# A change to a kernel

A Trainium2 kernel in raw Bass. Each change is traced through the code before it is run; then its result is given, and at the end why.

## The inputs

From the reference program:

~~~python
D_MODEL = 1024
BATCH = 1
SEQ = 256
DEPTH = 1
RET_HEADS = 8
RET_HEAD_DIM = 128
RET_WIDTH = RET_HEADS * RET_HEAD_DIM
RET_CHUNK = 128
ROPE_BASE = 10000.0
GN_EPS = 1e-5
POOL_WINDOWS = (2, 4, 8, 16)
POOL_GROUPS = len(POOL_WINDOWS)
POOL_WIDTH = D_MODEL
POOL_GROUP = POOL_WIDTH // POOL_GROUPS
N_BRANCHES = 2
IN_WIDTH = 4 * RET_WIDTH + POOL_WIDTH + N_BRANCHES * D_MODEL
N_EXPERTS = 32
TOP_K = 4
D_FF = D_MODEL
SWIGLU_ALPHA = 1.702
SWIGLU_LIMIT = 7.0
EXPERT_BLOCK = 128
PLE_DIM = 256
RMS_EPS = 1e-6
kernel_name = "hybrid_retention_pool_moe_block"
_drawn_inputs = setup_inputs
def setup_inputs(seed: int = 0) -> dict:
    key = jax.random.key(seed)
    ks = jax.random.split(key, 24)
    f32 = jnp.float32
    nrm = lambda k, shape, scale: jax.random.normal(k, shape, f32) * scale
    L = DEPTH
    return {
        "x": nrm(ks[0], (BATCH, SEQ, D_MODEL), 1.0),
        "p": nrm(ks[1], (DEPTH, BATCH, SEQ, PLE_DIM), 1.0),
        "positions": jnp.broadcast_to(jnp.arange(SEQ, dtype=jnp.int32)[None], (BATCH, SEQ)),
        "g_mix_norm": 1.0 + nrm(ks[2], (L, D_MODEL), 0.05),
        "w_in": nrm(ks[3], (L, D_MODEL, IN_WIDTH), D_MODEL ** -0.5),
        "g_ret_norm": 1.0 + nrm(ks[4], (L, RET_WIDTH), 0.05),
        "w_pool": nrm(ks[5], (L, POOL_GROUPS, POOL_GROUP, POOL_GROUP), POOL_GROUP ** -0.5),
        "pool_scale": 1.0 + nrm(ks[6], (L, POOL_WIDTH), 0.05),
        "w_branch": nrm(ks[7], (L, N_BRANCHES, RET_WIDTH, D_MODEL), RET_WIDTH ** -0.5),
        "w_out": nrm(ks[8], (L, D_MODEL, D_MODEL), D_MODEL ** -0.5),
        "g_ffn_norm": 1.0 + nrm(ks[9], (L, D_MODEL), 0.05),
        "w_router": nrm(ks[10], (L, D_MODEL, N_EXPERTS), D_MODEL ** -0.5),
        "b_router": nrm(ks[11], (L, N_EXPERTS), 0.01),
        "w_gate_up": nrm(ks[12], (L, N_EXPERTS, D_MODEL, 2 * D_FF), D_MODEL ** -0.5),
        "b_gate_up": nrm(ks[13], (L, N_EXPERTS, 2 * D_FF), 0.01),
        "w_down": nrm(ks[14], (L, N_EXPERTS, D_FF, D_MODEL), D_FF ** -0.5),
        "b_down": nrm(ks[15], (L, N_EXPERTS, D_MODEL), 0.01),
        "g_ple_norm": 1.0 + nrm(ks[16], (L, D_MODEL), 0.05),
        "w_ple_gate": nrm(ks[17], (L, D_MODEL, D_MODEL), D_MODEL ** -0.5),
        "w_ple_proj": nrm(ks[18], (L, PLE_DIM, D_MODEL), PLE_DIM ** -0.5),
        "g_final": 1.0 + nrm(ks[19], (D_MODEL,), 0.05),
    }
def setup_inputs(seed=0):
    import zlib
    import numpy as np
    out = dict(_drawn_inputs(seed))
    spreads = {}
    factors = {'b_gate_up': 8.0, 'b_down': 8.0, 'g_ple_norm': 7.371}
    for name, (base, spread) in spreads.items():
        noise = np.random.default_rng([zlib.crc32(name.encode()), seed]).standard_normal(out[name].shape)
        drawn = base * np.exp(spread * noise) if base else spread * noise
        out[name] = __import__('jax').numpy.asarray(drawn.astype(out[name].dtype))
    for name, factor in factors.items():
        out[name] = (out[name] * factor).astype(out[name].dtype)
    return out
~~~

## The kernel

This version passes the check below. Parts that the changes do not touch are left out, as marked.

~~~python
from contextlib import ExitStack
import concourse.bass as bass
from concourse import mybir
F32 = mybir.dt.float32
F32R = mybir.dt.float32r
I32 = mybir.dt.int32
ALU = mybir.AluOpType
ACT = mybir.ActivationFunctionType
AX = mybir.AxisListType
P = 128
SEQ, D = 256, 1024
TILES = SEQ // P
KD = D // P
HEADS = 8
N_EXPERTS, TOP_K = 32, 4
# ... lines 16 to 24 left out
SLOTS, SLOT = 12, 2048
N = 512
COLUMN_BLOCKS = [0, 1, 2, 3, 4, 5, 8, 9, 6, 7, 10, 11, 12, 13]
POOL_AFTER = 12
MIXER_SLOTS = 6
POOL_CHUNK = 2 * POOL_AFTER
BRANCH, OUT = len(COLUMN_BLOCKS), len(COLUMN_BLOCKS) + 4
MIXER_BLOCKS = OUT + 2
MIXER_CHUNKS = 2 * MIXER_BLOCKS + 1
PARTS = 4
# ... lines 35 to 50 stand in the diff
def ahead(block):
    return min(PARTS * (block + 1) + PIECES, PARTS * MIXER_BLOCKS)
IDENT, INVF = 0, P
EARLY = INVF + 64
TRI = EARLY
ONES = TRI + P
# ... lines 57 to 61 left out
POOLM = EYE + N_EXPERTS
# ... lines 63 to 67 left out
        self.gathered = sem(tag + "_gathered")
        self.hg_ready = sem(tag + "_hg_ready")
        self.sel_ready = sem(tag + "_sel_ready")
        self.gate_ready = sem(tag + "_gate_ready")
        self.up_read = sem(tag + "_up_read")
# ... lines 73 to 75 left out
        self.actT_ready = sem(tag + "_actT_ready")
        self.os_ready = sem(tag + "_os_ready")
        self.sw_ready = sem(tag + "_sw_ready")
        self.swt_done = sem(tag + "_swt_done")
        self.st_ready = sem(tag + "_st_ready")
        self.scattered = sem(tag + "_scattered")
        self.acc_done = sem(tag + "_acc_done")
        self.chunk_used = sem(tag + "_chunk_used")
        self.pair_done = sem(tag + "_pair_done")
        self.order = sem(tag + "_order")
        self.loaded = [sem(f"{tag}_loaded{i}") for i in range(BIGS)]
class Count:
    def __init__(self):
        self.n, self.base = 0, 0
    def enter(self, turns_before, per_turn):
        self.start, self.per_turn, self.before = self.n, per_turn, self.n
        self.base, self.n = turns_before * per_turn, self.n
# ... lines 93 to 97 left out
def build(nc, t):
    ctx = ExitStack()
    with ctx:
        def sem(name):
            return ctx.enter_context(nc.semaphore(name))
        def sb(name, shape, over=None, before=0):
            views = []
            if over:
                with ExitStack() as freed:
                    if before:
                        freed.enter_context(nc.sbuf_tensor(name + "_before", [P, before], F32))
# ... lines 109 to 115 stand in the diff
        hT, over_hT = sb("hT", transposed, (("over_hT", transposed),))
        B = [sb(f"B{i}", [P, 2048], ((f"over_B{i}", transposed),)) for i in range(9)]
        over_B2, over_B3, over_B4, over_B5 = (B[i][1] for i in (2, 3, 4, 5))
        B = [buffers[0] for buffers in B]
# ... lines 120 to 129 left out
        ps = ctx.enter_context(nc.psum_tensor("ps", [P, 8, N], F32))
        ident = const[:, IDENT:IDENT + P]
        tri = const[:, TRI:TRI + P]
        ones = const[:, ONES:ONES + P]
# ... lines 134 to 160 left out
        gate, up, sig = B[0][:, D:2 * D], B[1][:, 0:D], B[1][:, D:2 * D]
# ... lines 162 to 164 left out
        actT = B[2][:, 0:D].rearrange("p (k s) -> p k s", k=KD)
        slot_rows = B[2][:, D:2 * D]
        scatterT = B[3][:, 0:SEQ]
        onehot, weighted = (B[3][:, i:i + SEQ].rearrange("p (t s) -> p t s", t=TILES) for i in (256, 512))
        p_in = B[3][:, 768:1280].rearrange("p (t n) -> p t n", t=TILES)
        pT = B[3][:, 1280:1792].rearrange("p (c s) -> p c s", c=2)
        EP = N_EXPERTS + 2
        at = [0]
# ... lines 173 to 175 left out
        combT = piece(SEQ)[0:N_EXPERTS, :]
        rank = piece(TILES * EP).rearrange("p (t e) -> p t e", t=TILES)
        comb = piece(TILES * EP).rearrange("p (t e) -> p t e", t=TILES)
# ... lines 179 to 181 left out
        mask = piece(TILES * N_EXPERTS).rearrange("p (t e) -> p t e", t=TILES)
# ... lines 183 to 185 left out
        count_f = piece(N_EXPERTS)[0:1, :]
# ... lines 187 to 193 left out
        ple = rows(B[7])
        b_down = B[8][0:N_EXPERTS, 0:D]
# ... lines 196 to 206 left out
        vec_order = sem("vec_order")
        extra_loaded = [sem(f"extra_loaded{i}") for i in range(EXTRAS)]
        mixer_loaded = [sem(f"mixer_loaded{i}") for i in range(MIXER_SLOTS)]
        hi_ready, lo_ready = sem("hi_ready"), sem("lo_ready")
# ... lines 211 to 216 left out
        hT_first, logitT_psum, logitT_ready = map(sem, ("hT_first", "logitT_psum", "logitT_ready"))
# ... lines 218 to 228 left out
        mask_ready, comb_ready, route_psum, route_ready = map(sem, ("mask_ready", "comb_ready", "route_psum", "route_ready"))
        bias_psum, bias_read, ple_read = map(sem, ("bias_psum", "bias_read", "ple_read"))
        pT_psum, pT_ready, ple_psum = sem("pT_psum"), sem("pT_ready"), sem("ple_psum")
        gate_sig, out_ready = sem("gate_sig"), sem("out_ready")
        first = ExpertSemaphores(sem, "first")
        more = ExpertSemaphores(sem, "more")
        used, loaded = first.chunk_used, first.loaded
        fine_loaded = mixer_loaded + [sem(f"fine_loaded{i}") for i in range(MIXER_SLOTS, SLOTS)]
        block = ctx.enter_context(nc.Block())
        def two_banks(b):
# ... lines 239 to 245 stand in the diff
            dve_blocks = [0, 1, 2, 3, 8, 9]
            if j in dve_blocks:
# ... lines 248 to 310 stand in the diff
            with eng.If(top_count > BLOCK):
                if before:
                    eng.wait_ge(*before)
                with eng.Fori(0, N_EXPERTS) as e:
                    for half in range(2):
                        low = (1 + 2 * half) * BLOCK
                        n_tokens = eng.value_load(counts[0:1, bass.ds(e, 1)], min_val=0, max_val=SEQ)
                        with eng.If(n_tokens > low):
                            body(2 * e + half, e, low)
                            eng.sem_inc(left_body[name], 1)
# ... lines 321 to 326 left out
        def _(sp):
# ... lines 328 to 357 left out
            for half in range(2):
                for n in range(2):
                    load(chunk, w_out[:, 4 * half:4 * half + 4, n * N:(n + 1) * N], 4)
                    chunk += 1
# ... lines 362 to 389 stand in the diff
            sp.wait_ge(piece_used, PARTS * (BRANCH + 3))
            load_fine(12)
# ... lines 392 to 431 stand in the diff
                    sp.sem_inc(more.loaded[s], 32)
            sp.wait_ge(route_ready, 1)
            more_pairs("sp", sp, body, skipped, before=(used, ALL_USED))
            w_gate = t["w_ple_gate"][0].rearrange("(k p) n -> p k n", p=P)
# ... lines 436 to 444 stand in the diff
                sp.dma_start(t["y"][0, i * P:(i + 1) * P, :], result[:, i, :]).then_inc(stored, 16)
            sp.wait_ge(stored, 16 * TILES)
        @block.tensor
        def _(pe):
            def mm(out, lhsT, rhs, start, stop):
                return pe.matmul(out, lhsT, rhs, start=start, stop=stop, skip_group_check=True)
            def transpose_bank(src, bank, j, done):
# ... lines 452 to 456 left out
                last.then_inc(done, 1)
            def transpose16(src, done, free=None):
                for j in range(KD // 2):
                    if free:
                        semaphore, value, per_bank = free
                        pe.wait_ge(semaphore, value + per_bank * j)
# ... lines 463 to 475 stand in the diff
                    if ready:
                        pe.wait_ge(*ready(part))
                    pe.wait_ge(lo_ready, PARTS * block + part + 1)
                    products(PARTS * block + part, part, 0, parts, n_bank)
                    products(PARTS * block + part, part, 1, parts, n_bank).then_inc(piece_used, 1)
            def project_by_tile(block, parts, n_bank, first_done):
                for part in range(PARTS):
                    pe.wait_ge(lo_ready, PARTS * block + part + 1)
                    last = products(PARTS * block + part, part, 0, parts, n_bank)
                last.then_inc(first_done, 1)
                for part in range(PARTS):
                    products(PARTS * block + part, part, 1, parts, n_bank).then_inc(piece_used, 1)
            def up_bias(s, pair, banks=range(4)):
                pe.wait_ge(s.sel_ready, pair + 1)
                for n in banks:
                    mm(ps[:, n, :], sel[0:2 * N_EXPERTS, :], bias_all[:, n * N:(n + 1) * N], True, False)
# ... lines 492 to 641 left out
            def gather(s, pair):
# ... lines 643 to 650 left out
                last.then_inc(s.gathered, 1)
            def both(s, pair, weights, lhsT, c, width, bank, frees):
                for n in range(width // N):
                    for h in range(2):
                        last = mm(ps[h * BLOCK:(h + 1) * BLOCK, bank + n, :], lhsT[:, c, h * BLOCK:(h + 1) * BLOCK],
                                  weights(s, pair, h, c)[:, n * N:(n + 1) * N], width == D and c == 0, c == KD - 1)
# ... lines 657 to 771 stand in the diff
                pe.wait_ge(first.acc_done, 4 * PAIRS)
# ... lines 773 to 785 stand in the diff
            pe.wait_ge(x_ready, 2 * TILES + 4)
# ... lines 787 to 791 left out
        def _(pool):
            own = [0]
            def step(ins):
                own[0] += 1
                ins.then_inc(mean_square, 1)
                pool.wait_ge(mean_square, own[0])
# ... lines 798 to 813 left out
        def _(act_eng):
            e = act_eng
            e.dma_start(const[:, 0:EARLY], t["const"][:, 0:EARLY]).then_inc(early_loaded, 16)
            split = [0]
            def split_hi(end):
                for p in range(split[0], end):
                    if p % 2 == 0:
# ... lines 821 to 827 stand in the diff
                    if c % 2 == 0:
                        e.wait_ge(psum, n + c // 2 + 1)
                    nc.scalar.activation(parts[0][:, c, :], ps[:, bank + c // 2, (c % 2) * SEQ:(c % 2 + 1) * SEQ], ACT.Copy,
                                         scale=vecs[:, g + c:g + c + 1]).then_inc(done, 1)
# ... lines 832 to 925 left out
            def sigmoid(s, pair):
                e.wait_ge(s.gate_ready, pair + 1)
                nc.scalar.activation(sig, gate, ACT.Sigmoid, scale=ALPHA).then_inc(s.sig_ready, 1)
# ... lines 929 to 956 stand in the diff
                read_actT(more, j)
                read_down(more, j)
                e.wait_ge(more.pair_done, j + 1)
# ... lines 960 to 963 left out
            e.wait_ge(used, ALL_USED)
# ... lines 965 to 999 left out
        def _(dve):
# ... lines 1001 to 1003 left out
            def step(ins, s=None):
                s = s or order[0]
                c = counts_of.setdefault(id(s), Count())
                ins.then_inc(s, 1)
                c.n += 1
                dve.wait_ge(s, c.value())
            def own(s):
                return counts_of.setdefault(id(s), Count())
# ... lines 1012 to 1018 left out
            def post(ins, s):
                counts_of.setdefault(id(s), Count()).n += 1
                ins.then_inc(s, 1)
            split = [0]
# ... lines 1023 to 1030 stand in the diff
                    if c % 2 == 0:
                        dve.wait_ge(high, n + c + 2)
                    post(ve.scalar_tensor_tensor(parts[1][:, c, :], ps[:, bank + c // 2, (c % 2) * SEQ:(c % 2 + 1) * SEQ],
# ... lines 1034 to 1100 left out
            def select_bias(s, experts):
                for h, e in enumerate(experts):
                    (step if h else post)(ve.tensor_scalar(sel[0:2 * N_EXPERTS, h * BLOCK:(h + 1) * BLOCK], ones[0:2 * N_EXPERTS, 0:BLOCK],
                                                           const[0:2 * N_EXPERTS, bass.ds(e + EYE, 1)], None, ALU.mult),
                                          s.sel_ready if h else order[0])
# ... lines 1106 to 1182 left out
            def softmax():
                dve.wait_ge(exp_ready, TILES)
                step(ve.tensor_tensor(expo, expo, mask, ALU.mult))
                step(ve.tensor_reduce(tot, expo, AX.X, ALU.add))
                step(ve.reciprocal(tot, tot))
# ... lines 1188 to 1195 stand in the diff
            def make_onehot(s, experts, lows=(0, 0)):
                for h, (e, low) in enumerate(zip(experts, lows)):
                    for i in range(TILES):
                        last = h == 1 and i == TILES - 1
                        (step if last else post)(ve.tensor_scalar(onehot[:, i, h * BLOCK:(h + 1) * BLOCK],
                                                                  const[:, IOTA + low:IOTA + low + BLOCK],
                                                                  rank[:, i, bass.ds(e, 1)], None, ALU.is_equal),
                                                 s.onehot_ready if last else order[0])
            def make_weighted(s, experts, lows=(0, 0)):
                for h, (e, low) in enumerate(zip(experts, lows)):
                    for i in range(TILES):
                        last = h == 1 and i == TILES - 1
                        step(ve.tensor_scalar(weighted[:, i, h * BLOCK:(h + 1) * BLOCK],
                                              const[:, IOTA + low:IOTA + low + BLOCK],
                                              rank[:, i, bass.ds(e, 1)], comb[:, i, bass.ds(e, 1)],
                                              ALU.is_equal, ALU.mult), s.sw_ready if last else None)
            def read_gather(s, pair):
                dve.wait_ge(s.gathered, pair + 1)
                for b in range(2):
# ... lines 1215 to 1221 stand in the diff
                step(ve.scalar_tensor_tensor(up, up, 1.0, gate, ALU.add, ALU.mult))
                dve.wait_ge(s.sig_ready, pair + 1)
                for half in range(2):
                    columns = slice(half * N, (half + 1) * N)
# ... lines 1226 to 1285 stand in the diff
                for s, n in more_turn.items():
                    own(s).n, own(s).base = 0, j * n
# ... lines 1288 to 1295 left out
                dve.sem_inc(more.pair_done, 1)
# ... lines 1297 to 1349 left out
        at = POOLM + 3 * P * i
# ... lines 1351 to 1367 left out
~~~

## The check

Each version is built for the chip and then run in the instruction-level simulator with its race detector on. The run must end, and the outputs must be finite and agree with the reference within bounds. A version can fail by a data race, a semaphore race, a deadlock, NaN or inf, wrong values, a read of memory that it has not written, or a refusal by the build. The simulator fills memory that was never written with NaN and refuses most reads of bytes that still belong to an earlier tile. The race detector takes semaphore waits and drains, with what follows from them, as order. Queue order serves between TensorE's matmuls and transposes, except in the row-tile case below; on another engine it does not order a compute instruction's write after an earlier compute instruction's read, whatever the distance. It also counts as data races, when nothing orders them, two engines on one PSUM bank and 32-partition quadrant, reads included; two matmuls from different row tiles of one tiling mode into one bank and quadrant; and two Pool instructions in which different Q7 cores both read or both write the same 16 partitions, the cores being counted from each operand's start partition. A wait on an engine's compute instruction covers its earlier compute instructions. Most reads of SBUF or PSUM bytes last written under another tensor's name are refused, padding included.

## Change 1, to the kernel above

~~~diff
--- before.py
+++ after.py
@@ -35,16 +35,17 @@
 PIECE = 2 * N
 PIECES = 6
 PAIRS = N_EXPERTS // 2
-EMBED_PAIR, REST_PAIR = PAIRS // 4, PAIRS // 2
 BIG = 2 * SLOT
-FINE_UP, FINE = 2 * KD, 3 * KD
-BIG_UP, PER_PAIR = KD, KD + KD // 2
+FINE = 2 * KD
+BIG_UP, PER_TURN = KD, KD + KD // 2
 RING = (0, 1, 2, 4, 5, 3)
 BIGS = len(RING)
 FINE_RING = (0, 1, 2, 3, 4, 5, 8, 9, 10, 11, 6, 7)
-EXTRAS = 6
-ALL_USED = FINE + (PAIRS - 1) * PER_PAIR
+EXTRAS = FINE - SLOTS
+ALL_USED = FINE + (PAIRS - 1) * PER_TURN + KD // 2
+EMBED_TURN, ROUTE_TURN, BIAS_TURN = 5, 8, 11
 PLE_BLOCK = MIXER_BLOCKS
+PLE_RAW = (10, 11, 6, 7)
 def chunk_of(piece):
     c = piece // 2
     return c + (c >= POOL_CHUNK)
@@ -109,7 +110,8 @@
                     for n, part in over:
                         views.append(freed.enter_context(nc.sbuf_tensor(n, part, F32R)))
             return [ctx.enter_context(nc.sbuf_tensor(name, shape, F32))] + views
-        ring, w_split = sb("ring", [P, SLOTS, SLOT], (("w_split", [P, PIECES, 2, PIECE]),), MIXER_SLOTS * SLOT)
+        pieces = [P, PIECES, 2, PIECE]
+        ring, w_tail, w_split = sb("ring", [P, SLOTS, SLOT], (("w_tail", pieces), ("w_split", pieces)))
         x, = sb("x", [P, TILES, D])
         transposed = [P, KD, SEQ]
         xn, over_xn = sb("xn", [P, TILES, D], (("over_xn", transposed),))
@@ -239,7 +241,7 @@
             return ps[:, b:b + 2, :].rearrange("p b n -> p (b n)")
         def bank_cols(b, n=KD):
             return ps[:, b, :].rearrange("p (k s) -> p k s", k=n)
-        SUM_BANKS = (6, 7, 4, 5)
+        SUM_BANKS = (4, 5, 6, 7)
         def across(ap, n):
             return ap.unsqueeze(2).to_broadcast([P, ap.shape[1], n])
         def block_read(j):
@@ -248,63 +250,61 @@
                 return read_dve, 2 * (dve_blocks.index(j) + 1)
             act_blocks = [4, 5, 6, 7, 10, 11, 12, 13]
             return read_act, 2 * (act_blocks.index(j) + 1)
-        extra_places = (B[2][:, :], B[1][:, :], hT[:, :, :].rearrange("p k s -> p (k s)"), B[5][:, :], B[7][:, :], B[6][:, :])
+        extra_places = (B[2][:, :], B[7][:, :], B[6][:, :], B[1][:, :])
         def is_fine(s, pair):
             return s is first and isinstance(pair, int) and pair == 0
-        def fine_unit(f):
-            if f < SLOTS:
-                return FINE_RING[f]
-            return FINE_RING[f - SLOTS] if f >= SLOTS + EXTRAS else None
+        def is_last_down(s, pair):
+            return s is first and isinstance(pair, int) and pair == PAIRS - 1
         def fine_slot(f):
-            return extra_places[f - SLOTS] if fine_unit(f) is None else ring[:, fine_unit(f), :]
+            return extra_places[f - SLOTS] if f >= SLOTS else ring[:, FINE_RING[f], :]
         def fine_signal(f):
-            return extra_loaded[f - SLOTS] if fine_unit(f) is None else fine_loaded[fine_unit(f)]
+            return extra_loaded[f - SLOTS] if f >= SLOTS else fine_loaded[FINE_RING[f]]
         def big_slot(q):
             at = RING[q % BIGS]
             return ring[:, 2 * at:2 * at + 2, :].rearrange("p a n -> p (a n)")
+        def down_chunk(s, pair, h, c):
+            return (0 if is_last_down(s, pair) else BIG_UP) + 2 * (c // 4) + h
         def up_weights(s, pair, h, c):
             if is_fine(s, pair):
                 return fine_slot(2 * c + h)
             return big_slot(2 * (c // 2) + h)[:, (c % 2) * SLOT:(c % 2 + 1) * SLOT]
         def down_weights(s, pair, h, c):
-            if is_fine(s, pair):
-                return fine_slot(FINE_UP + 2 * (c // 2) + h)[:, (c % 2) * D:(c % 2 + 1) * D]
-            return big_slot(BIG_UP + 2 * (c // 4) + h)[:, (c % 4) * D:(c % 4 + 1) * D]
-        def blocks_of(s, pair, down):
-            if is_fine(s, pair):
-                return 2 if down else 1
-            return 4 if down else 2
-        def used_after(s, pair, down):
-            if is_fine(s, pair):
-                return FINE if down else FINE_UP
-            done = PER_PAIR if down else BIG_UP
-            return PER_PAIR * pair + done + (FINE - PER_PAIR if s is first else 0)
+            return big_slot(down_chunk(s, pair, h, c))[:, (c % 4) * D:(c % 4 + 1) * D]
+        def used_up(s, pair):
+            if s is more:
+                return PER_TURN * pair + BIG_UP
+            return FINE if is_fine(s, pair) else PER_TURN * pair + FINE - PER_TURN + BIG_UP
+        def used_down(s, pair):
+            if s is more:
+                return PER_TURN * pair + PER_TURN
+            return ALL_USED if is_last_down(s, pair) else PER_TURN * pair + PER_TURN + FINE
         def piece_of(p):
-            at = p // 2 - 2 * PLE_BLOCK if p >= PARTS * PLE_BLOCK else chunk_of(p) % MIXER_SLOTS
+            at = PLE_RAW[p // 2 - 2 * PLE_BLOCK] if p >= PARTS * PLE_BLOCK else chunk_of(p) % MIXER_SLOTS
             return ring[:, at, (p % 2) * PIECE:(p % 2 + 1) * PIECE]
+        def split_of(p):
+            if p >= PARTS * PLE_BLOCK:
+                return w_tail[:, (p - PARTS * PLE_BLOCK) % PIECES, :, :]
+            return w_split[:, p % PIECES, :, :]
         def piece_loaded(eng, p):
             if p >= PARTS * PLE_BLOCK:
-                at = p // 2 - 2 * PLE_BLOCK
-                eng.wait_ge(mixer_loaded[at], 16 * (turns_before(at) + 2))
+                eng.wait_ge(fine_loaded[PLE_RAW[p // 2 - 2 * PLE_BLOCK]], 32)
             else:
                 c = chunk_of(p)
                 eng.wait_ge(mixer_loaded[c % MIXER_SLOTS], 16 * (c // MIXER_SLOTS + 1))
         def turns_before(unit):
             return len(range(unit, MIXER_CHUNKS, MIXER_SLOTS)) if unit < MIXER_SLOTS else 0
         def fine_ready(eng, f):
-            if fine_unit(f) is None:
-                eng.wait_ge(fine_signal(f), 16)
+            before = turns_before(FINE_RING[f]) if f < SLOTS else 0
+            eng.wait_ge(fine_signal(f), 16 * (before + 1))
+        def up_ready(eng, s, pair, h, c):
+            if is_fine(s, pair):
+                fine_ready(eng, 2 * c + h)
             else:
-                again = f >= SLOTS + EXTRAS
-                eng.wait_ge(fine_signal(f), 16 * (turns_before(fine_unit(f)) + 1 + again))
-        def big_ready(eng, s, pair, q):
-            before = 1 if s is first else 0
-            eng.wait_ge(s.loaded[RING[q % BIGS]], 32 * pair + 16 * (q // BIGS + 1) - 32 * before)
-        def expert_ready(eng, s, pair, h, c, down):
-            if is_fine(s, pair):
-                fine_ready(eng, FINE_UP + 2 * (c // 2) + h if down else 2 * c + h)
-            else:
-                big_ready(eng, s, pair, BIG_UP + 2 * (c // 4) + h if down else 2 * (c // 2) + h)
+                q = 2 * (c // 2) + h
+                eng.wait_ge(s.loaded[RING[q % BIGS]], 32 * pair + 16 * (q // BIGS + 1) - (32 if s is first else 0))
+        def down_ready(eng, s, pair, h, c):
+            q = down_chunk(s, pair, h, c)
+            eng.wait_ge(s.loaded[RING[q % BIGS]], 32 * pair + 16 * (q // BIGS + 1))
         left_body = {n: sem(f"left_body_{n}") for n in ("sp", "pe", "act", "dve")}
         def more_pairs(name, eng, body, skipped, before=None):
             top_count = eng.value_load(count_top[0:1, 0:1], min_val=0, max_val=SEQ)
@@ -362,28 +362,25 @@
             assert chunk == MIXER_CHUNKS
             def load_fine(f):
                 e, c = f % 2, f // 2
-                if f < FINE_UP:
-                    w = t["w_gate_up"][0, e, 2 * P * (c // 2):2 * P * (c // 2 + 1), :]
-                    w = w.rearrange("(p j) n -> p j n", j=2)[:, c % 2, :]
+                w = t["w_gate_up"][0, e, 2 * P * (c // 2):2 * P * (c // 2 + 1), :]
+                sp.dma_start(fine_slot(f), w.rearrange("(p j) n -> p j n", j=2)[:, c % 2, :]).then_inc(fine_signal(f), 16)
+            def load_up(s, q, e):
+                w = t["w_gate_up"][0, bass.ds(e, 1), 2 * P * (q // 2):2 * P * (q // 2 + 1), :]
+                sp.dma_start(big_slot(q), w.rearrange("e (p j) n -> p (e j n)", j=2)).then_inc(s.loaded[RING[q % BIGS]], 16)
+            def load_down(s, q, m, e):
+                w = t["w_down"][0, bass.ds(e, 1), 4 * P * m:4 * P * (m + 1), :]
+                sp.dma_start(big_slot(q), w.rearrange("e (p j) n -> p (e j n)", j=4)).then_inc(s.loaded[RING[q % BIGS]], 16)
+            def load_turn(q, turn):
+                if q < BIG_UP:
+                    load_up(first, q, 2 * turn + q % 2)
                 else:
-                    c -= KD
-                    w = t["w_down"][0, e, 4 * P * (c // 2):4 * P * (c // 2 + 1), :]
-                    w = w.rearrange("(p j) n -> p j n", j=4)[:, 2 * (c % 2):2 * (c % 2) + 2, :].rearrange("p j n -> p (j n)")
-                sp.dma_start(fine_slot(f), w).then_inc(fine_signal(f), 16)
-            def load_big(s, q, e):
-                if q < BIG_UP:
-                    m = q // 2
-                    w = t["w_gate_up"][0, bass.ds(e, 1), 2 * P * m:2 * P * (m + 1), :].rearrange("e (p j) n -> p (e j n)", j=2)
-                else:
-                    m = (q - BIG_UP) // 2
-                    w = t["w_down"][0, bass.ds(e, 1), 4 * P * m:4 * P * (m + 1), :].rearrange("e (p j) n -> p (e j n)", j=4)
-                sp.dma_start(big_slot(q), w).then_inc(s.loaded[RING[q % BIGS]], 16)
+                    load_down(first, q, (q - BIG_UP) // 2, 2 * turn - 2 + q % 2)
             def load_early(f):
                 former = MIXER_CHUNKS - 1 - (MIXER_CHUNKS - 1 - f) % MIXER_SLOTS
                 sp.wait_ge(lo_ready, 2 * (former - 1) + 2)
                 load_fine(f)
             def load_after_piece(f):
-                piece = PARTS * MIXER_BLOCKS - 1 - (PARTS * MIXER_BLOCKS - 1 - (fine_unit(f) - MIXER_SLOTS)) % PIECES
+                piece = PARTS * MIXER_BLOCKS - 1 - (PARTS * MIXER_BLOCKS - 1 - (FINE_RING[f] - MIXER_SLOTS)) % PIECES
                 sp.wait_ge(piece_used, piece + 1)
                 load_fine(f)
             load_early(5)
@@ -392,40 +389,37 @@
             load_early(0)
             load_early(1)
             sp.wait_ge(branch_read, 3)
-            load_fine(16)
+            load_fine(13)
             load_early(2)
             load_early(3)
             sp.wait_ge(branch_read, 4)
-            load_fine(17)
+            load_fine(14)
             sp.wait_ge(mT_psum, 4)
-            load_fine(13)
+            load_fine(15)
             load_early(4)
-            for f in range(6, 12):
+            for f in range(6, SLOTS):
                 load_after_piece(f)
-            load_fine(15)
-            sp.wait_ge(logitT_psum, 1)
-            load_fine(14)
-            for q in range(3):
+            for q in range(BIGS):
                 sp.wait_ge(used, 2 * q + 2)
-                load_big(first, q, 2 + q % 2)
-            for f in range(SLOTS + EXTRAS, FINE):
-                sp.wait_ge(used, f - SLOTS - EXTRAS + 7)
-                load_fine(f)
-            for q in range(3, BIGS):
-                sp.wait_ge(used, SLOTS + EXTRAS + 2 * (q - 3) + 2)
-                load_big(first, q, 2 + q % 2)
-            for q in range(BIGS, PER_PAIR):
+                load_turn(q, 1)
+            for q in range(BIGS, PER_TURN):
                 sp.wait_ge(used, FINE + q - BIGS + 1)
-                load_big(first, q, 2 + q % 2)
-            with sp.Fori(2, PAIRS) as pair:
-                for q in range(PER_PAIR):
-                    sp.wait_ge(used, PER_PAIR * pair + q + FINE - PER_PAIR - BIGS + 1)
-                    load_big(first, q, 2 * pair + q % 2)
+                load_turn(q, 1)
+            with sp.Fori(2, PAIRS) as turn:
+                for q in range(PER_TURN):
+                    sp.wait_ge(used, PER_TURN * turn + q + FINE - PER_TURN - BIGS + 1)
+                    load_turn(q, turn)
+            for q in range(KD // 2):
+                sp.wait_ge(used, PER_TURN * (PAIRS - 1) + q + FINE - BIGS + 1)
+                load_down(first, q, q // 2, N_EXPERTS - 2 + q % 2)
             def body(j, e, low):
-                for q in range(PER_PAIR):
+                for q in range(PER_TURN):
                     if q >= BIGS:
-                        sp.wait_ge(more.chunk_used, PER_PAIR * j + q - BIGS + 1)
-                    load_big(more, q, e)
+                        sp.wait_ge(more.chunk_used, PER_TURN * j + q - BIGS + 1)
+                    if q < BIG_UP:
+                        load_up(more, q, e)
+                    else:
+                        load_down(more, q, (q - BIG_UP) // 2, e)
                 sp.wait_ge(more.pair_done, j + 1)
             def skipped():
                 for s in range(BIGS):
@@ -436,9 +430,9 @@
             for n in range(2):
                 for half in range(2):
                     at = 2 * n + half
-                    sp.wait_ge(used, ALL_USED - BIGS + at // 2 + 1)
-                    sp.dma_start(ring[:, at, :].rearrange("p (k n) -> p k n", k=4),
-                                 w_gate[:, 4 * half:4 * half + 4, n * N:(n + 1) * N]).then_inc(mixer_loaded[at], 16)
+                    sp.wait_ge(used, ALL_USED - BIGS + n + 1)
+                    sp.dma_start(ring[:, PLE_RAW[at], :].rearrange("p (k n) -> p k n", k=4),
+                                 w_gate[:, 4 * half:4 * half + 4, n * N:(n + 1) * N]).then_inc(fine_loaded[PLE_RAW[at]], 16)
             for i in range(TILES):
                 sp.wait_ge(scaled, i + 1)
                 sp.wait_ge(out_ready, i + 1)
@@ -463,13 +457,13 @@
                     transpose_bank(src, 4 + j, j, done)
             def products(piece, part, i, parts, n_bank):
                 hi, lo = parts
-                at = piece % PIECES
+                split = split_of(piece)
                 out, tokens = ps[:, n_bank + i, :], slice(i * P, (i + 1) * P)
                 for kk in range(2):
                     c, columns = 2 * part + kk, slice(kk * N, (kk + 1) * N)
-                    mm(out, hi[:, c, tokens], w_split[:, at, 0, columns], c == 0, False)
-                    mm(out, hi[:, c, tokens], w_split[:, at, 1, columns], False, False)
-                    last = mm(out, lo[:, c, tokens], w_split[:, at, 0, columns], False, c == KD - 1)
+                    mm(out, hi[:, c, tokens], split[:, 0, columns], c == 0, False)
+                    mm(out, hi[:, c, tokens], split[:, 1, columns], False, False)
+                    last = mm(out, lo[:, c, tokens], split[:, 0, columns], False, c == KD - 1)
                 return last
             def project(block, parts, n_bank, ready=None):
                 for part in range(PARTS):
@@ -657,115 +651,123 @@
                         if frees and n == width // N - 1:
                             last.then_inc(s.chunk_used, 1)
             def gate_up(s, pair):
-                per = blocks_of(s, pair, False)
+                per = 1 if is_fine(s, pair) else 2
                 for c in range(KD):
                     if c % 4 == 0:
                         pe.wait_ge(s.hg_ready, 2 * pair + 1 + c // 4)
                     if c % per == 0:
                         for h in range(2):
-                            expert_ready(pe, s, pair, h, c, False)
+                            up_ready(pe, s, pair, h, c)
                     both(s, pair, up_weights, hg, c, 2 * D, 0, c % per == per - 1)
             def act_to_width(s, pair):
                 for half in range(2):
                     pe.wait_ge(s.act_ready, 2 * pair + half + 1)
                     for j in range(4):
-                        last = pe.transpose(ps[:, half, j * P:(j + 1) * P], gate[:, half * N + j:(half + 1) * N:4], ident)
+                        last = pe.transpose(ps[:, 6 + half, j * P:(j + 1) * P], gate[:, half * N + j:(half + 1) * N:4], ident)
                     last.then_inc(s.act_xposed, 1)
             def down(s, pair, bank=4):
-                per = blocks_of(s, pair, True)
                 for c in range(KD):
                     if c % 4 == 0:
                         pe.wait_ge(s.actT_ready, 2 * pair + 1 + c // 4)
-                    if c % per == 0:
                         for h in range(2):
-                            expert_ready(pe, s, pair, h, c, True)
-                    both(s, pair, down_weights, actT, c, D, bank, c % per == per - 1)
+                            down_ready(pe, s, pair, h, c)
+                    both(s, pair, down_weights, actT, c, D, bank, c % 4 == 3)
             def scatter_weights(s, pair):
                 pe.wait_ge(s.sw_ready, pair + 1)
-                pe.wait_ge(s.up_read, pair + 1)
                 for i in range(TILES):
-                    last = pe.transpose(ps[:, 2, i * P:(i + 1) * P], weighted[:, i, :], ident)
+                    last = pe.transpose(ps[:, 3, i * P:(i + 1) * P], weighted[:, i, :], ident)
                 last.then_inc(s.swt_done, 1)
-            def scatter(s, pair):
+            def scatter(s, pair, actT_read=None):
                 pe.wait_ge(s.st_ready, pair + 1)
                 pe.wait_ge(s.os_ready, pair + 1)
                 for i in range(4):
                     n, tile = i // 2, i % 2
+                    if actT_read is not None and n:
+                        pe.wait_ge(s.actT_ready, actT_read + i - 1)
                     mm(ps[:, SUM_BANKS[i], :], scatterT[:, tile * P:(tile + 1) * P],
                        slot_rows[:, n * N:(n + 1) * N], True, True).then_inc(s.scattered, 1)
-            def project_ple():
-                pe.wait_ge(first.os_ready, EMBED_PAIR + 1)
-                pe.wait_ge(first.hg_ready, 2 * (EMBED_PAIR + 2))
+            def project_ple(turn):
+                pe.wait_ge(first.up_read, turn + 1)
                 pe.wait_ge(p_loaded, 16)
                 pe.wait_ge(proj_loaded, 16)
                 for c in range(2):
                     for i in range(TILES):
-                        last = pe.transpose(ps[:, 4, c * SEQ + i * P:c * SEQ + (i + 1) * P],
+                        last = pe.transpose(ps[:, 3, c * SEQ + i * P:c * SEQ + (i + 1) * P],
                                             p_in[:, i, c * P:(c + 1) * P], ident)
                 last.then_inc(pT_psum, 1)
                 pe.wait_ge(pT_ready, 1)
                 for i in range(4):
                     n, tile = i // 2, i % 2
                     for c in range(2):
-                        last = mm(ps[:, SUM_BANKS[i], :], pT[:, c, tile * P:(tile + 1) * P],
+                        last = mm(ps[:, i, :], pT[:, c, tile * P:(tile + 1) * P],
                                   w_proj[:, c, n * N:(n + 1) * N], c == 0, c == 1)
                     last.then_inc(ple_psum, 1)
-            def route_rest():
+                pe.wait_ge(ple_read, 4)
+            def route_rest(turn):
                 pe.wait_ge(comb_ready, 1)
-                pe.wait_ge(first.hg_ready, 2 * (REST_PAIR + 2))
+                pe.wait_ge(first.up_read, turn + 1)
                 for i in range(TILES):
-                    pe.transpose(ps[0:N_EXPERTS, 7, i * P:(i + 1) * P], comb[:, i, 0:N_EXPERTS], ident)
+                    pe.transpose(ps[0:N_EXPERTS, 3, i * P:(i + 1) * P], comb[:, i, 0:N_EXPERTS], ident)
                 for i in range(TILES):
-                    last = mm(ps[0:1, 7, SEQ:SEQ + N_EXPERTS], ones[:, 0:1], mask[:, i, :], i == 0, i == TILES - 1)
+                    last = mm(ps[0:1, 3, SEQ:SEQ + N_EXPERTS], ones[:, 0:1], mask[:, i, :], i == 0, i == TILES - 1)
                 last.then_inc(route_psum, 1)
-            def output_bias():
+                pe.wait_ge(route_ready, 1)
+            def output_bias(turn):
                 pe.wait_ge(late_loaded, 32)
-                pe.wait_ge(first.os_ready, REST_PAIR + 1)
                 pe.wait_ge(route_ready, 1)
+                pe.wait_ge(first.up_read, turn + 1)
                 for i in range(4):
                     n, tile = i // 2, i % 2
-                    mm(ps[:, SUM_BANKS[i], :], combT[:, tile * P:(tile + 1) * P], b_down[:, n * N:(n + 1) * N],
+                    mm(ps[:, i, :], combT[:, tile * P:(tile + 1) * P], b_down[:, n * N:(n + 1) * N],
                        True, True).then_inc(bias_psum, 1)
-            def pair_steps(pair, is_first=False, is_last=False, has_rest=False, has_embedding=False):
+                pe.wait_ge(bias_read, 4)
+            def pair_turn(turn, is_first=False, is_last=False):
                 if not is_first:
-                    pe.wait_ge(first.st_ready, pair)
-                    up_bias(first, pair)
-                gate_up(first, pair)
+                    pe.wait_ge(first.up_read, turn)
+                    scatter_weights(first, turn - 2)
+                pe.wait_ge(first.hg_ready, 2 * turn + 2)
+                act_to_width(first, turn - 1)
+                pe.wait_ge(first.up_read, turn)
+                up_bias(first, turn, range(0, 3))
                 if not is_first:
-                    scatter(first, pair - 1)
-                    scatter_weights(first, pair)
-                    act_to_width(first, pair)
-                    if not is_last:
-                        pe.wait_ge(first.acc_done, 4 * pair - 2)
-                        gather(first, pair + 1)
+                    pe.wait_ge(first.st_ready, turn - 1)
+                up_bias(first, turn, range(3, 4))
+                if not is_first:
+                    scatter(first, turn - 2, 2 * turn - 1)
+                gate_up(first, turn)
+                if is_first:
+                    pe.wait_ge(first.actT_ready, 2 * turn)
                 else:
-                    gather(first, 1)
-                    scatter_weights(first, 0)
-                    act_to_width(first, 0)
-                if is_last:
-                    pe.wait_ge(first.acc_done, 4 * pair - 2)
-                elif not is_first:
-                    pe.wait_ge(first.acc_done, 4 * pair)
-                down(first, pair, 6 if is_last else 4)
-                if has_embedding:
-                    project_ple()
-                    pe.wait_ge(ple_read, 4)
-                if has_rest:
-                    route_rest()
-                    output_bias()
-                    pe.wait_ge(bias_read, 4)
+                    pe.wait_ge(first.acc_done, 4 * turn - 4)
+                if not is_last:
+                    gather(first, turn + 1)
+                down(first, turn - 1)
             pe.wait_ge(xn_ready, TILES)
             gather(first, 0)
-            pair_steps(0, is_first=True)
-            with pe.Fori(1, EMBED_PAIR) as pair:
-                pair_steps(pair)
-            pair_steps(EMBED_PAIR, has_embedding=True)
-            with pe.Fori(EMBED_PAIR + 1, REST_PAIR) as pair:
-                pair_steps(pair)
-            pair_steps(REST_PAIR, has_rest=True)
-            with pe.Fori(REST_PAIR + 1, PAIRS - 1) as pair:
-                pair_steps(pair)
-            pair_steps(PAIRS - 1, is_last=True)
+            gate_up(first, 0)
+            gather(first, 1)
+            pair_turn(1, is_first=True)
+            with pe.Fori(2, EMBED_TURN) as turn:
+                pair_turn(turn)
+            pair_turn(EMBED_TURN)
+            project_ple(EMBED_TURN)
+            with pe.Fori(EMBED_TURN + 1, ROUTE_TURN) as turn:
+                pair_turn(turn)
+            pair_turn(ROUTE_TURN)
+            route_rest(ROUTE_TURN)
+            with pe.Fori(ROUTE_TURN + 1, BIAS_TURN) as turn:
+                pair_turn(turn)
+            pair_turn(BIAS_TURN)
+            output_bias(BIAS_TURN)
+            with pe.Fori(BIAS_TURN + 1, PAIRS - 1) as turn:
+                pair_turn(turn)
+            pair_turn(PAIRS - 1, is_last=True)
+            pe.wait_ge(first.up_read, PAIRS)
+            scatter_weights(first, PAIRS - 2)
+            act_to_width(first, PAIRS - 1)
+            scatter(first, PAIRS - 2, 2 * PAIRS - 1)
+            scatter_weights(first, PAIRS - 1)
+            down(first, PAIRS - 1, 0)
             pe.wait_ge(first.acc_done, 4 * (PAIRS - 1))
             scatter(first, PAIRS - 1)
             def body(j, e, low):
@@ -773,13 +775,14 @@
                 gather(more, j)
                 up_bias(more, j)
                 gate_up(more, j)
+                pe.wait_ge(more.up_read, j + 1)
                 scatter_weights(more, j)
                 act_to_width(more, j)
                 down(more, j)
                 scatter(more, j)
                 pe.wait_ge(more.pair_done, j + 1)
             def skipped():
-                for s, n in ((more.gathered, 1), (more.chunk_used, PER_PAIR), (more.swt_done, 1),
+                for s, n in ((more.gathered, 1), (more.chunk_used, PER_TURN), (more.swt_done, 1),
                              (more.act_xposed, 2), (more.scattered, 4)):
                     pe.sem_inc(s, n)
             more_pairs("pe", pe, body, skipped)
@@ -821,7 +824,7 @@
                         piece_loaded(e, p)
                     if p >= PIECES:
                         e.wait_ge(piece_used, p - PIECES + 1)
-                    nc.scalar.copy(w_split[:, p % PIECES, 0, :], piece_of(p)).then_inc(hi_ready, 1)
+                    nc.scalar.copy(split_of(p)[:, 0, :], piece_of(p)).then_inc(hi_ready, 1)
                 split[0] = max(end, split[0])
             def high(parts, psum, n, g, done, bank=4, blocks=range(KD)):
                 for c in blocks:
@@ -929,28 +932,26 @@
             def read_actT(s, pair):
                 for half in range(2):
                     e.wait_ge(s.act_xposed, 2 * pair + half + 1)
-                    nc.scalar.copy(B[2][:, half * N:(half + 1) * N], ps[:, half, :]).then_inc(s.actT_ready, 1)
+                    nc.scalar.copy(B[2][:, half * N:(half + 1) * N], ps[:, 6 + half, :]).then_inc(s.actT_ready, 1)
             def read_down(s, pair, bank=4):
-                e.wait_ge(s.chunk_used, used_after(s, pair, True))
+                e.wait_ge(s.chunk_used, used_down(s, pair))
                 nc.scalar.copy(slot_rows, two_banks(bank)).then_inc(s.os_ready, 1)
+            def pair_turn(turn):
+                read_actT(first, turn - 1)
+                sigmoid(first, turn)
+                read_down(first, turn - 1)
             sigmoid(first, 0)
-            read_actT(first, 0)
-            read_down(first, 0)
-            def inner_pair(pair):
-                sigmoid(first, pair)
-                read_actT(first, pair)
-                read_down(first, pair)
             e.dma_start(w_proj, t["w_ple_proj"][0].rearrange("(c p) n -> p c n", p=P)).then_inc(proj_loaded, 16)
-            with e.Fori(1, EMBED_PAIR) as pair:
-                inner_pair(pair)
-            inner_pair(EMBED_PAIR)
+            pair_turn(1)
+            with e.Fori(2, EMBED_TURN) as turn:
+                pair_turn(turn)
+            pair_turn(EMBED_TURN)
             e.wait_ge(pT_psum, 1)
-            nc.scalar.copy(pT, bank_cols(4, 2)).then_inc(pT_ready, 1)
-            with e.Fori(EMBED_PAIR + 1, PAIRS - 1) as pair:
-                inner_pair(pair)
-            sigmoid(first, PAIRS - 1)
+            nc.scalar.copy(pT, bank_cols(3, 2)).then_inc(pT_ready, 1)
+            with e.Fori(EMBED_TURN + 1, PAIRS) as turn:
+                pair_turn(turn)
             read_actT(first, PAIRS - 1)
-            read_down(first, PAIRS - 1, 6)
+            read_down(first, PAIRS - 1, 0)
             def body(j, ex, low):
                 e.wait_ge(first.scattered, 4 * PAIRS)
                 sigmoid(more, j)
@@ -1023,8 +1024,8 @@
             def split_lo(end):
                 for p in range(split[0], end):
                     dve.wait_ge(hi_ready, p + 1)
-                    post(ve.tensor_tensor(w_split[:, p % PIECES, 1, :], piece_of(p), w_split[:, p % PIECES, 0, :].bitcast(F32),
-                                          ALU.subtract), lo_ready)
+                    hi, lo = split_of(p)[:, 0, :], split_of(p)[:, 1, :]
+                    post(ve.tensor_tensor(lo, piece_of(p), hi.bitcast(F32), ALU.subtract), lo_ready)
                 split[0] = max(end, split[0])
             def low(parts, g, high, n, done, bank=4, blocks=range(KD)):
                 for c in blocks:
@@ -1188,8 +1189,8 @@
                 step(ve.tensor_tensor(comb[:, :, 0:N_EXPERTS], expo, across(tot, N_EXPERTS), ALU.mult), comb_ready)
             def read_route():
                 dve.wait_ge(route_psum, 2)
-                step(ve.tensor_copy(combT, ps[0:N_EXPERTS, 7, 0:SEQ]))
-                step(ve.tensor_copy(count_f, ps[0:1, 7, SEQ:SEQ + N_EXPERTS]))
+                step(ve.tensor_copy(combT, ps[0:N_EXPERTS, 3, 0:SEQ]))
+                step(ve.tensor_copy(count_f, ps[0:1, 3, SEQ:SEQ + N_EXPERTS]))
                 step(ve.tensor_copy(counts, count_f))
                 step(ve.tensor_reduce(count_top_f, count_f, AX.X, ALU.max))
                 step(ve.tensor_copy(count_top, count_top_f), route_ready)
@@ -1215,7 +1216,7 @@
                     g = vecs[:, G_HG + 4 * b:G_HG + 4 * b + 4]
                     step(ve.tensor_tensor(hg[:, 4 * b:4 * b + 4, :], bank_cols(6 + b, 4), across(g, P), ALU.mult), s.hg_ready)
             def clamp(s, pair):
-                dve.wait_ge(s.chunk_used, used_after(s, pair, False))
+                dve.wait_ge(s.chunk_used, used_up(s, pair))
                 step(ve.tensor_scalar(gate, two_banks(0), LIMIT, None, ALU.min), s.gate_ready)
                 step(ve.tensor_scalar(up, two_banks(2), LIMIT, -LIMIT, ALU.min, ALU.max), s.up_read)
             def activate(s, pair):
@@ -1226,60 +1227,73 @@
                     step(ve.tensor_tensor(gate[:, columns], up[:, columns], sig[:, columns], ALU.mult), s.act_ready)
             def read_weights(s, pair):
                 dve.wait_ge(s.swt_done, pair + 1)
-                step(ve.tensor_copy(scatterT, ps[:, 2, 0:SEQ]), s.st_ready)
+                step(ve.tensor_copy(scatterT, ps[:, 3, 0:SEQ]), s.st_ready)
             def accumulate(s, pair):
                 for i in range(4):
                     dve.wait_ge(s.scattered, 4 * pair + i + 1)
                     n, tile = i // 2, i % 2
                     z = x[:, tile, n * N:(n + 1) * N]
                     step(ve.tensor_tensor(z, z, ps[:, SUM_BANKS[i], :], ALU.add), s.acc_done)
-            def pair_steps(pair, is_first=False, is_last=False, has_rest=False, has_embedding=False):
+            def pair_turn(turn, is_first=False, is_last=False):
+                if not is_first:
+                    read_weights(first, turn - 2)
+                    accumulate(first, turn - 2)
                 if not is_last:
-                    make_onehot(first, (2 * pair + 2, 2 * pair + 3))
-                make_weighted(first, (2 * pair, 2 * pair + 1))
-                clamp(first, pair)
+                    make_onehot(first, (2 * turn + 2, 2 * turn + 3))
+                make_weighted(first, (2 * turn - 2, 2 * turn - 1))
+                clamp(first, turn)
                 if not is_last:
-                    select_bias(first, (2 * pair + 2, 2 * pair + 3))
-                activate(first, pair)
-                if not is_first:
-                    accumulate(first, pair - 1)
-                read_weights(first, pair)
+                    select_bias(first, (2 * turn + 2, 2 * turn + 3))
+                activate(first, turn)
                 if not is_last:
-                    read_gather(first, pair + 1)
-                if has_embedding:
-                    for i in range(4):
-                        dve.wait_ge(ple_psum, i + 1)
-                        n, tile = i // 2, i % 2
-                        step(ve.tensor_copy(ple[:, tile, n * N:(n + 1) * N], ps[:, SUM_BANKS[i], :]), ple_read)
-                if has_rest:
-                    read_route()
-                    for i in range(4):
-                        dve.wait_ge(bias_psum, i + 1)
-                        n, tile = i // 2, i % 2
-                        z = x[:, tile, n * N:(n + 1) * N]
-                        step(ve.tensor_tensor(z, z, ps[:, SUM_BANKS[i], :], ALU.add), bias_read)
+                    read_gather(first, turn + 1)
+            def read_ple():
+                for i in range(4):
+                    dve.wait_ge(ple_psum, i + 1)
+                    n, tile = i // 2, i % 2
+                    step(ve.tensor_copy(ple[:, tile, n * N:(n + 1) * N], ps[:, i, :]), ple_read)
+            def add_output_bias():
+                for i in range(4):
+                    dve.wait_ge(bias_psum, i + 1)
+                    n, tile = i // 2, i % 2
+                    z = x[:, tile, n * N:(n + 1) * N]
+                    step(ve.tensor_tensor(z, z, ps[:, i, :], ALU.add), bias_read)
             make_onehot(first, (0, 1))
             softmax()
             read_gather(first, 0)
-            pair_steps(0, is_first=True)
+            make_onehot(first, (2, 3))
+            clamp(first, 0)
+            select_bias(first, (2, 3))
+            activate(first, 0)
+            read_gather(first, 1)
+            pair_turn(1, is_first=True)
             def per_turn(s, order_sem):
                 return {s.onehot_ready: 1, s.sw_ready: 1, s.gate_ready: 1, s.up_read: 1, s.acc_done: 4,
                         s.act_ready: 2, s.hg_ready: 2, s.st_ready: 1, s.sel_ready: 1,
                         order_sem: 3 + 3 + 1 + 1}
-            turn = per_turn(first, vec_order)
-            def inner_pairs(begin, end):
-                with dve.Fori(begin, end) as pair:
-                    for s, n in turn.items():
-                        own(s).enter(pair - begin, n)
-                    pair_steps(pair)
-                    for s in turn:
+            steady = per_turn(first, vec_order)
+            def inner_turns(begin, end):
+                with dve.Fori(begin, end) as turn:
+                    for s, n in steady.items():
+                        own(s).enter(turn - begin, n)
+                    pair_turn(turn)
+                    for s in steady:
                         own(s).leave(end - begin)
-            inner_pairs(1, EMBED_PAIR)
-            pair_steps(EMBED_PAIR, has_embedding=True)
-            inner_pairs(EMBED_PAIR + 1, REST_PAIR)
-            pair_steps(REST_PAIR, has_rest=True)
-            inner_pairs(REST_PAIR + 1, PAIRS - 1)
-            pair_steps(PAIRS - 1, is_last=True)
+            inner_turns(2, EMBED_TURN)
+            pair_turn(EMBED_TURN)
+            read_ple()
+            inner_turns(EMBED_TURN + 1, ROUTE_TURN)
+            pair_turn(ROUTE_TURN)
+            read_route()
+            inner_turns(ROUTE_TURN + 1, BIAS_TURN)
+            pair_turn(BIAS_TURN)
+            add_output_bias()
+            inner_turns(BIAS_TURN + 1, PAIRS - 1)
+            pair_turn(PAIRS - 1, is_last=True)
+            read_weights(first, PAIRS - 2)
+            make_weighted(first, (N_EXPERTS - 2, N_EXPERTS - 1))
+            accumulate(first, PAIRS - 2)
+            read_weights(first, PAIRS - 1)
             accumulate(first, PAIRS - 1)
             more_turn = per_turn(more, more.order)
             def body(j, e, low):
~~~

### Trace

**1. The hunks in order.**
- Constants: `FINE` = 16, `PER_TURN` = 12, `EXTRAS` = 4, `ALL_USED` = 16+180+4 = 200. New turn numbers are 5, 8 and 11, and `PLE_RAW` is new.
- `ring` gets two freed views, `w_tail` and `w_split`.
- `SUM_BANKS` becomes (4,5,6,7).
- `extra_places` shrinks to B2, B7, B6, B1. Chunk, used and ready helpers are rewritten (`used_up`, `used_down`, `up_ready`, `down_ready`).
- SP: fine loads cover gate/up only. Each turn loads up(turn) and down(turn-1), and four last down chunks follow. The PLE raw loads move to `fine_loaded`.
- PE: `products` uses `split_of`. `act_to_width` uses banks 6, 7 and `scatter_weights` bank 3. `scatter` gains `actT_read`. `pair_turn` replaces `pair_steps`, and PLE, route and bias work uses banks 0 to 3.
- ACT: `read_actT` reads banks 6, 7. `pair_turn` runs `read_actT`, `sigmoid`, `read_down`.
- DVE: `read_weights` and `accumulate` lag by two turns, and the helper blocks are split out.

**2. Space and views.** One view is 6·2·1024·4 = 49,152 bytes; two make 98,304, the size of `ring` (12·2048·4). `w_split` keeps its old offset, 6·2048·4 = 49,152. `w_tail` covers units 0 to 5, while `PLE_RAW` names units 10, 11, 6, 7, so raw and split bytes are disjoint. Space does not grow.

**3. Early fine loads.** `load_fine(13)` and `load_fine(14)` now fill B7 and B6 behind `branch_read` 3 and 4, the waits that formerly guarded those places under numbers 16 and 17. `load_fine(15)` fills B1 behind `mT_psum` 4, formerly number 13. `load_fine(12)` fills B2 as before. B1 is next written by `clamp(first, 0)` behind `used_up` = 16, after every fine chunk has been read.

**4. Big chunks over fine units.** `wait_ge(used, 2 * q + 2)`: q=0 takes units 0,1 (f 0,1; used 2); q=3 takes big 4, units 8,9 (f 6,7; used 8); q=5 takes big 3, units 6,7 (f 10,11; used 12). All match `FINE_RING`. For q=6, used ≥ 17 means chunk 0 of turn 1 is finished. This agrees with six big slots.

**5. Counts of `chunk_used`.** Pair 0 gives 16. Turn 1 gives 8, reaching 24; `used_up(first,1)` = 12+16-12+8 = 24. Then down(0) gives 4, reaching 28; `used_down(first,0)` = 0+12+16 = 28. Last up: 180+12 = 192. Down(14) ends at 196, and down(15) ends at 200 = `ALL_USED`.

**6. Counts of `loaded`.** Each slot gets two loads a turn, 32. Turn 1 up asks for 16 or 32. Down(0), q = 8..11, asks for 32. Last down, q = 0..3, asks for 480+16 = 496, and 15 turns plus one load give 496. These are reachable.

**7. Turn 1 on PE.** `gate_up(first, 0)` waits `hg_ready` 2, so banks 6, 7 are read before `gather(first, 1)`. DVE then runs `clamp(0)`, `select_bias`, `activate(0)`, `read_gather(1)`, giving `hg_ready` 4, `sel_ready` 2, `act_ready` 2. PE passes `wait_ge(first.hg_ready, 2 * turn + 2)` = 4, transposes pair 0 into banks 6, 7 (`act_xposed` 2), writes the bias and runs gate/up for pair 1. ACT copies both halves, so `actT_ready` = 2, which meets `wait_ge(first.actT_ready, 2 * turn)` = 2 before gather(2) reuses banks 6, 7. Down(0) runs, then ACT posts `os_ready` 1. DVE writes weighted(0), clamps and activates pair 1, and reads gather(2): `hg_ready` = 6. No stall here.

**8. Turn 2 on PE.** `up_read` ≥ 2 holds, and `scatter_weights(first, 0)` writes bank 3 after that read. DVE copies it in `read_weights(first, 0)`: `st_ready` 1. `hg_ready` ≥ 6 holds, and `act_to_width(first, 1)` raises `act_xposed` to 4. ACT's `read_actT(first, 1)` raises `actT_ready` to 4. Bias in banks 0 to 2 follows, then bank 3 after `st_ready` ≥ 1.

**9. The scatter of turn 2.** Can its added wait always be met? The call is `scatter(first, turn - 2, 2 * turn - 1)`, so `actT_read` = 3. Inside stands `pe.wait_ge(s.actT_ready, actT_read + i - 1)` for n = 1.
- i=0, 1: no such wait; banks 4, 5; `scattered` 1, 2.
- i=2: 3+2-1 = 4, met by pair 1's second half; bank 6; `scattered` 3.
- i=3: 3+3-1 = 5.

**10. Who can supply 5?** The printed source of `first.actT_ready` is `read_actT`, one increment per half. The totals in `down`, `2 * pair + 1 + c // 4`, and the turn 1 wait for 2 fit exactly two increments per pair. Pairs 0 and 1 give 4. The fifth comes from `read_actT(first, 2)`, first half, which waits `act_xposed` ≥ 5. That increment belongs to `act_to_width(first, 2)`, which PE issues in turn 3, behind the wait it is standing on. ACT cannot run ahead: in turn 2 its `sigmoid(first, 2)` needs `gate_ready` 3 from `clamp(2)`.

**11. The other engines.** DVE in turn 2 stands in `accumulate(first, 0)` at `scattered` ≥ 4, which has reached 3, so `clamp(2)` is not issued. ACT stands at `gate_ready`. SP stalls on `used`, since gate/up of turn 2 never starts. The cycle is closed. A middle turn (9) would ask for 19 with 18 available, and the tail call `scatter(first, PAIRS - 2, 2 * PAIRS - 1)` asks for 33 with 32 ever posted by pairs 0 to 15.

**12. Correction considered.** Could an unseen line add one to `actT_ready`? The left-out parts cannot be read, but an extra count would let `down` start before its half was copied, so the printed arithmetic speaks against it.

**13. Remaining places.** `project_ple`, `route_rest` and `output_bias` use banks 0 to 3 behind `up_read` ≥ turn+1, and each ends with a wait on its reader. `B[2]` slot rows are rewritten after `used_down`, behind the previous scatter in PE order. In the tail, down(15) on banks 0, 1 follows `up_read` ≥ 16. Nothing printed before turn 2 shows an unordered access.

**14. Weighing.** The unreachable wait at i=3 is met on every schedule at turn 2, before any output is stored. The forecast is a hang on PE, with DVE, ACT and SP waiting behind it.

Verdict before the run: it deadlocks (chance of passing: 3 in 100).

### Result

The version deadlocked.

~~~text
DeadlockException: Deadlock detected!
simulate(): machine quiescent with 19 timeline(s) still parked — deadlock:
  core 0 I-2164: parked on SemWait { wait: SyncWait { sync_type: semaphore, id: 198, ant_name: Some("first_actT_ready"), wait_mode: sem_ge_reg, wait_value: None, wait_reg: Some("PE_tmp_2161") }, receive_overhead_ns: 29 }
  core 0 I-4190: parked on SemWait { wait: SyncWait { sync_type: semaphore, id: 137, ant_name: Some("ss_ready"), wait_mode: sem_ge_imm, wait_value: Some(6), wait_reg: None }, receive_overhead_ns: 35 }
  core 0 I-4578: parked on SemWait { wait: SyncWait { sync_type: semaphore, id: 193, ant_name: Some("first_gate_ready"), wait_mode: sem_ge_reg, wait_value: None, wait_reg: Some("Activation_tmp_4575") }, receive_overhead_ns: 8 }
  core 0 I-5386: parked on SemWait { wait: SyncWait { sync_type: semaphore, id: 203, ant_name: Some("first_scattered"), wait_mode: sem_ge_reg, wait_value: None, wait_reg: Some("DVE_tmp_5383") }, receive_overhead_ns: 7 }
[cut]
~~~

## Trying a fix

Steps 9 and 10 found it: PE's register wait on `first_actT_ready` is the bank 7 wait at i=3, reached in turn 2. `actT_read + i - 1` counts one half too many; bank 6 needs `2 * turn - 1`, bank 7 `2 * turn`. Mending the shared expression also corrects the tail call.

~~~diff
--- before.py
+++ after.py
@@ -684,5 +684,5 @@
                     n, tile = i // 2, i % 2
                     if actT_read is not None and n:
-                        pe.wait_ge(s.actT_ready, actT_read + i - 1)
+                        pe.wait_ge(s.actT_ready, actT_read + i - 2)
                     mm(ps[:, SUM_BANKS[i], :], scatterT[:, tile * P:(tile + 1) * P],
                        slot_rows[:, n * N:(n + 1) * N], True, True).then_inc(s.scattered, 1)
~~~

Turn 2 now waits for 3 and 4, and the tail for 31 and 32, all posted by transposes already issued. Each bank is still overwritten only after ACT has copied its half. No space or count changes. The remaining risk is a later fault in the lagged accumulation, the PLE part or left-out lines; the printed bank handovers and `loaded` and `used` totals agree, so passing is likely. Chance of passing: 88 in 100.

The patched version passed the check.

The run confirms that PE's waits can now be met and that no other fault shows in the simulator with these inputs; the patched version was not run on a chip. The patch cures the fault: each of banks 6 and 7 waits for the copy of its own half and for nothing later. It gives up no part of the change. One wording of the try is loose: the counts 3, 4, 31 and 32 are posted by ACT's copies in `read_actT`, which wait for transposes that PE has already issued, not by the transposes themselves.

## Why change 1 failed

The rule comes from the code: a wait cannot ask for more increments than its sources can post while the waiting engine stands at it. Before the change `act_to_width` used banks 0 and 1, apart from `SUM_BANKS`, so `scatter` needed no wait on `actT_ready`. With the transposes moved to banks 6 and 7 it needs one. A chip would be harmed too (not run): the Trainium skill's page on debugging hangs lists unsatisfiable semaphore waits as a usual cause.

The trace in hindsight. The forecast was right, by the real cause; steps 9 and 10 decided it. Recounted, the figures of step 11 also hold: turn 9 asks 19 with 18 available, and the tail asks 33 with 32. The PE, DVE and ACT stalls in step 11 match the parked semaphores; the printed part of the message does not show SP's stall on `used`. Step 12 reasoned about left-out lines; the park on `first_actT_ready` shows that no unseen increment supplied the missing one. The patched version's pass supports, for the simulator, steps 2 to 6 and 13 (views, early loads, counts, work on the lower banks), with no second fault there. It settles nothing about the chip.

To carry over. When a pipelined kernel gains a per-bank wait with an index offset, compute its value at each loop index and compare it with the increments that can be posted without the waiting engine passing that wait. Here the first in-loop trip and its last index already show the excess of one.
